# A change to a kernel

A Trainium2 kernel in raw Bass. Each change is traced through the code before it is run; then its result is given, and at the end why.

## The inputs

From the reference program:

~~~python
D_MODEL = 1024
BATCH = 1
SEQ = 2048
DEPTH = 1
MEM_LEN = 256
SB_HEADS = 4
SB_HEAD_DIM = 128
SB_WIDTH = SB_HEADS * SB_HEAD_DIM
Q_BLOCK = 128
POOL_WINDOWS = (2, 4, 8, 16)
POOL_GROUPS = 4
POOL_GROUP_DIM = 128
POOL_WIDTH = POOL_GROUPS * POOL_GROUP_DIM
LRU_BLOCKS = 8
LRU_BLOCK_DIM = 64
LRU_WIDTH = LRU_BLOCKS * LRU_BLOCK_DIM
CONV_WIDTH = 4
LRU_C = 8.0
XA_HEADS = 4
XA_HEAD_DIM = 128
XA_WIDTH = XA_HEADS * XA_HEAD_DIM
N_BRANCH = 4
BRANCH_WIDTH = 512
DN_ALPHA = (2 * DEPTH) ** 0.25
DN_BETA = (8 * DEPTH) ** -0.25
LN_EPS = 1e-5
SPLIT_SIZES = (SB_WIDTH, SB_WIDTH, SB_WIDTH, SB_WIDTH, POOL_WIDTH, POOL_WIDTH, LRU_WIDTH, LRU_WIDTH, XA_WIDTH, XA_WIDTH, N_BRANCH * D_MODEL)
IN_WIDTH = 10 * 512 + N_BRANCH * D_MODEL
kernel_name = 'hybrid_stickbreak_pool_rglru_memxattn'
_drawn_inputs = setup_inputs
def setup_inputs(seed: int = 0) -> dict:
    key = jax.random.key(seed)
    ks = jax.random.split(key, 20)
    f32 = jnp.float32
    nrm = lambda k, shape, fan_in, mult=1.0: jax.random.normal(k, shape, f32) * (fan_in ** -0.5) * mult
    x = jax.random.normal(ks[0], (BATCH, SEQ, D_MODEL), f32)
    mem = jax.random.normal(ks[1], (BATCH, MEM_LEN, D_MODEL), f32)
    w_in = nrm(ks[2], (DEPTH, D_MODEL, IN_WIDTH), D_MODEL)
    w_pool = nrm(ks[3], (DEPTH, POOL_GROUPS, POOL_GROUP_DIM, POOL_GROUP_DIM), POOL_GROUP_DIM)
    pool_scale = 1.0 + 0.02 * jax.random.normal(ks[4], (DEPTH, POOL_WIDTH), f32)
    conv_w = nrm(ks[5], (DEPTH, CONV_WIDTH, LRU_WIDTH), CONV_WIDTH)
    conv_b = 0.01 * jax.random.normal(ks[6], (DEPTH, LRU_WIDTH), f32)
    w_rg = nrm(ks[7], (DEPTH, LRU_BLOCKS, LRU_BLOCK_DIM, LRU_BLOCK_DIM), LRU_BLOCK_DIM)
    b_rg = 0.01 * jax.random.normal(ks[8], (DEPTH, LRU_WIDTH), f32)
    w_ig = nrm(ks[9], (DEPTH, LRU_BLOCKS, LRU_BLOCK_DIM, LRU_BLOCK_DIM), LRU_BLOCK_DIM)
    b_ig = 0.01 * jax.random.normal(ks[10], (DEPTH, LRU_WIDTH), f32)
    a_c = jax.random.uniform(ks[11], (DEPTH, LRU_WIDTH), f32, minval=0.9, maxval=0.999)
    sig = a_c ** (1.0 / LRU_C)
    lru_L = jnp.log(sig) - jnp.log1p(-sig)
    w_mem_kv = nrm(ks[12], (DEPTH, D_MODEL, 2 * XA_WIDTH), D_MODEL)
    w_branch = nrm(ks[13], (DEPTH, N_BRANCH, BRANCH_WIDTH, D_MODEL), BRANCH_WIDTH, DN_BETA)
    w_out = nrm(ks[14], (DEPTH, D_MODEL, D_MODEL), D_MODEL, DN_BETA)
    ln_g = 1.0 + 0.02 * jax.random.normal(ks[15], (DEPTH, D_MODEL), f32)
    ln_b = 0.02 * jax.random.normal(ks[16], (DEPTH, D_MODEL), f32)
    return {'x': x, 'mem': mem, 'w_in': w_in, 'w_pool': w_pool, 'pool_scale': pool_scale,
            'conv_w': conv_w, 'conv_b': conv_b, 'w_rg': w_rg, 'b_rg': b_rg, 'w_ig': w_ig, 'b_ig': b_ig,
            'lru_L': lru_L, 'w_mem_kv': w_mem_kv, 'w_branch': w_branch, 'w_out': w_out,
            'ln_g': ln_g, 'ln_b': ln_b}
def setup_inputs(seed=0):
    import zlib
    import numpy as np
    out = dict(_drawn_inputs(seed))
    spreads = {}
    factors = {'mem': 6.048,
     'pool_scale': 200.0,
     'conv_b': 200.0,
     'b_rg': 200.0,
     'b_ig': 200.0,
     'w_mem_kv': 5.701,
     'ln_g': 23.431,
     'ln_b': 23.421,
     'conv_w': 25.984,
     'w_rg': 64.0,
     'w_ig': 37.592,
     'lru_L': 44.536}
    for name, (base, spread) in spreads.items():
        noise = np.random.default_rng([zlib.crc32(name.encode()), seed]).standard_normal(out[name].shape)
        drawn = base * np.exp(spread * noise) if base else spread * noise
        out[name] = __import__('jax').numpy.asarray(drawn.astype(out[name].dtype))
    for name, factor in factors.items():
        out[name] = (out[name] * factor).astype(out[name].dtype)
    return out
~~~

## The kernel

This version passes the check below. Parts that the changes do not touch are left out, as marked.

~~~python
from contextlib import ExitStack
import concourse.bass as bass
from concourse import mybir
F32 = mybir.dt.float32
F32R = mybir.dt.float32r
ALU = mybir.AluOpType
ACT = mybir.ActivationFunctionType
AX_X = mybir.AxisListType.X
P = 128
SEQ = 2048
D = 1024
MEM = 256
HALVES = 2
T = SEQ // HALVES
C = 512
NC = T // C
KD = D // P
HEADS = 4
# ... lines 19 to 50 left out
HI_ORDER = ((0, 1, 2, 3, 4, 5, 10, 11, 6, 7, 8, 9, 12, 13), (4, 5, 0, 1, 10, 11, 2, 3, 6, 7, 8, 9, 12, 13))
LO_ORDER = ((0, 1, 2, 3, 4, 5, 6, 7, 8, 9, 10, 11, 12, 13), (4, 5, 0, 1, 2, 3, 6, 7, 8, 9, 10, 11, 12, 13))
BLOCKS = C // P
# ... lines 54 to 60 stand in the diff
        engine.wait_ge(semaphore, count)
def steps_of(half):
    out = []
    for c in range(NC):
        own = half * NC + c
        for k in range(own, -1, -1):
            for j in range(BLOCKS):
                out.append((c, k, j, C - P * (j + 1) if k == own else 0, k == own, k == 0))
    return out
STEPS = [steps_of(h) for h in range(HALVES)]
NS = [len(s) for s in STEPS]
ENDS = [[max(i for i, step in enumerate(s) if step[0] == c) for c in range(NC)] for s in STEPS]
ND = NC * BLOCKS
def first_step(half, h):
    return half * HEADS * NS[0] + h * NS[half]
def first_group(half, h):
    return first_step(half, h) // BLOCKS
def diagonals(half, h, s):
    return (half * HEADS + h) * ND + sum(step[4] for step in STEPS[half][:s + 1])
def filling(half, h):
# ... lines 81 to 94 stand in the diff
    l = g % PAIRS
    for name, first, n in (("head", 0, 0), ("merge", M0, 0), ("pool", POOL0, 1), ("merge", M1, 1), ("lru", LRU0, 2),
                           ("merge", M2, 2), ("xa", XA0, 3), ("merge", M3, 3)):
# ... lines 98 to 100 left out
def build(nc, xt, xrow, memt, w8, w4, wgate, wpool, prm, cst, ln_g, ln_b, out):
    with ExitStack() as ctx:
        base = (nc.sbuf_base + 31) // 32 * 32
        KIB = 1024
        def at(name, kib, shape, dt=F32):
            return nc.alloc_sbuf_tensor_at(name, [P] + shape, dt, offset=base + int(kib * KIB))
        def sem(name):
            return ctx.enter_context(nc.semaphore(name))
# ... lines 109 to 115 left out
        R = 148
        RC = R + 71.25
# ... lines 118 to 120 left out
        BRAW = [at(f"BRAW{i}", B + 2 * i, [KB, P]) for i in range(2)]
        BH = [at(f"BH{i}", B + 4 + 2 * i, [KB, P], F32R) for i in range(2)]
        BL = [at(f"BL{i}", B + 8 + 2 * i, [KB, P], F32R) for i in range(2)]
# ... lines 124 to 129 stand in the diff
        LHALO = at("LHALO", RC + 2.46875, [KB, 4])
        PHALO = at("PHALO", RC + 2.53125, [KB, HALO])
        SM = at("SM", RC + 2.78125, [32])
        SM2 = at("SM2", RC + 2.90625, [64])
        STATS = at("STATS", RC + 3.15625, [TB, 12])
        ST = [at(f"ST{i}", R + 4 * i, [T]) for i in range(3)]
        STL = [at(f"STL{i}", R + 4 * i, [T], F32R) for i in range(3)]
        KHT = [at(f"KHT{i}", R + 12 + 4 * i, [T], F32R) for i in range(2)]
# ... lines 138 to 147 stand in the diff
        YH = [at(f"YH{h}", R + k, [T], F32R) for h, k in enumerate((40, 32, 36, 44))]
        MB = [at(f"MB{i}", R + 60.25 + 4 * i, [T]) for i in range(2)]
        PS = [at(f"PS{i}", R + 32 + 4.0625 * i, [HALO + T]) for i in range(2)]
# ... lines 151 to 200 left out
        ZB, TB_ = [Z0, Z1], [JX, ACC]
# ... lines 202 to 204 left out
        w_raw, w_hi, s_raw = [sem(f"w_raw{i}") for i in range(2)], sem("w_hi"), sem("s_raw")
        a_lo, s_lo, t_lo = sem("a_lo"), sem("s_lo"), sem("t_lo")
        pr_done, cp_done, ad_done = sem("pr_done"), sem("cp_done"), sem("ad_done")
        x_in, t_raw, x_hi, x_lo = [sem(f"x_in{i}") for i in range(KD // 2)], sem("t_raw"), sem("x_hi"), sem("x_lo")
        big_raw = [sem(f"big_raw{k}") for k in range(FT)]
        c_in, c_made, exp_l, small = sem("c_in"), sem("c_made"), sem("exp_l"), sem("small")
        m_in = [sem(f"m_in{i}") for i in range(2)]
        mk_hi, mk_kept = sem("mk_hi"), sem("mk_kept")
        mk_done, mk_free, mv_done, mv_free = sem("mk_done"), sem("mk_free"), sem("mv_done"), sem("mv_free")
        q_kept, k_kept, v_kept, y_kept = sem("q_kept"), sem("k_kept"), sem("v_kept"), sem("y_kept")
        k_hi, k_lo, q_in, q_hi, q_lo = sem("k_hi"), sem("k_lo"), sem("q_in"), sem("q_hi"), sem("q_lo")
        k_in, v_in = [sem(f"k_in{i}") for i in range(2)], [sem(f"v_in{i}") for i in range(NV)]
# ... lines 217 to 223 stand in the diff
        branch_done, gate_sig, mu_done, merged = sem("branch_done"), sem("gate_sig"), sem("mu_done"), sem("merged")
        m_kept, mb_in, m_back = [sem(f"m_kept{i}") for i in range(2)], [sem(f"mb_in{i}") for i in range(2)], sem("m_back")
        pw_in, pw_hi, pw_lo = sem("pw_in"), sem("pw_hi"), sem("pw_lo")
        pl_f, pl_hi, pl_lo, mix_done = sem("pl_f"), sem("pl_hi"), sem("pl_lo"), sem("mix_done")
        gw_in, xc_act, xc_f = sem("gw_in"), sem("xc_act"), sem("xc_f")
        gates_done, l_sig, l_act = sem("gates_done"), sem("l_sig"), sem("l_act")
        l_var, l_root = sem("l_var"), sem("l_root")
        km_back, vm_back, xq_hi, xq_lo = sem("km_back"), sem("vm_back"), sem("xq_hi"), sem("xq_lo")
        sc_done, pt_hi, mx_done, ex_done = sem("sc_done"), sem("pt_hi"), sem("mx_done"), sem("ex_done")
        nm_done, tr_done, pt_done, xo_done = sem("nm_done"), sem("tr_done"), sem("pt_done"), sem("xo_done")
        wo_hi = sem("wo_hi")
        wo_dve, wo_pool = sem("wo_dve"), sem("wo_pool")
        mt_hi, mt_lod, mt_lop = sem("mt_hi"), sem("mt_lod"), sem("mt_lop")
        row_done, row_free, stat_done = sem("row_done"), sem("row_free"), sem("stat_done")
        xr_in, ln_in, var_done, std_done = [sem(f"xr_in{i}") for i in range(3)], sem("ln_in"), sem("var_done"), sem("std_done")
        inv_done, scaled, o_ready, o_rest = sem("inv_done"), sem("scaled"), sem("o_ready"), sem("o_rest")
        o_out = [sem(f"o_out{i}") for i in range(3)]
# ... lines 241 to 245 left out
        def y_count(half, n, h=KB):
            return half * NB * KB * NC + (n * KB + h) * NC
        def f_count(half, n, f=FT):
            return (half * NB + n) * FT + f
        def add_count(half, n, f=FT):
# ... lines 251 to 281 left out
        def _(sp):
# ... lines 283 to 315 left out
            def load_k(half, h, i):
# ... lines 317 to 319 left out
                wait_if(sp, z_done, BLOCKS * (n - 1))
                sp.dma_start(KC[n % 2][:].bitcast(F32), pk_k[h, :, k ^ 1]).then_inc(k_in[n % 2], 16)
            def load_v(half, h, i, u):
                n, k = 2 * (first_group(half, h) + i) + u, STEPS[half][BLOCKS * i][1]
                if i == 0 and u == 0:
                    sp.wait_ge(v_kept, 32 * (half * HEADS + h + 1))
                wait_if(sp, pv_done, n - NV + 1)
                first = BLOCKS * (k ^ 1) + 2 - 2 * u
                sp.dma_start(VC[n % NV][:].bitcast(F32), pk_v[h, :, first:first + 2]).then_inc(v_in[n % NV], 16)
            def piece(g, i):
                half, l = g // PAIRS, g % PAIRS
                head = l < 2 * HEADS
                if i == 1 and l + 1 < PAIRS and g != PAIRS:
                    load_w(g + 1, 1)
                elif i == 3 and head and l % 2:
                    keep_keys(g)
                elif i == 10 and head and l % 2 == 0:
                    keep_queries(g)
                elif i == 12 and l + 2 < PAIRS:
                    load_w(g + 2, 0)
                elif i == 13 and head and l % 2:
                    keep_values(g)
            def pair(g, after={}):
                for i in range(PIECES):
                    piece(g, i)
                    if i in after:
                        after[i]()
            def attention(half, h):
                ns, fill = NS[half], filling(half, h)
                for g, i in fill[:filled(half, h, -1)]:
                    piece(g, i)
                for s in range(ns + TAIL + 1):
                    if BLOCKS <= s and s % BLOCKS == 0 and s + BLOCKS < ns:
                        load_k(half, h, s // BLOCKS + 1)
                    if s in (ns, ns + 1) and h + 1 < HEADS:
                        load_k(half, h + 1, s - ns)
# ... lines 356 to 363 stand in the diff
            def load_merged(half, n, f):
                if f < 2:
                    wait_kept(sp, half, n - 1, f + 6)
# ... lines 367 to 405 left out
            def merge(half, n):
# ... lines 407 to 440 left out
                def load_out(ks, made):
                    for k in ks:
                        sp.wait_ge(pr_done, PRODUCTS * (g0 + 3) + made)
# ... lines 444 to 544 left out
        def _(pe):
# ... lines 546 to 555 left out
            ONE, SUMMED, TWO = (WH1, WL1), (WHS, WLS), (WH2, WL2)
            def piece(g, i, ks=(0, 1)):
                a, c, d = J[g % 2], J[(g + 1) % 2], J[2]
                half, l = g // PAIRS, g % PAIRS
                if l == 0:
                    pe.wait_ge(x_lo, NU * half + LO_ORDER[half].index(i) + 1)
                if ks[0]:
                    pass
                elif i == 0:
                    pe.wait_ge(a_lo, g + 1)
                    wait_if(pe, ad_done, 4 * (g - 1) + 2)
                    if 2 <= l <= 2 * HEADS and l % 2 == 0:
                        pe.wait_ge(v_blk, 2 * (half * HEADS + l // 2))
                    if l == 0 and half:
                        pe.wait_ge(row_free, 2 * TB * (half - 1) + 11)
                elif i == 2:
                    pe.wait_ge(s_lo, 2 * g + 1)
                    wait_if(pe, ad_done, 4 * (g - 1) + 3)
                    wait_if(pe, cp_done, 4 * (g - 1) + 4)
                elif i == 4:
                    wait_if(pe, ad_done, 4 * (g - 1) + 4)
                    if g == 0:
                        pe.wait_ge(mk_free, HEADS)
                elif i == 6:
                    pe.wait_ge(cp_done, 4 * g + 1)
                elif i == 8:
                    pe.wait_ge(s_lo, 2 * g + 2)
                    pe.wait_ge(cp_done, 4 * g + 2)
                elif i == 10:
                    pe.wait_ge(cp_done, 4 * g + 3)
                elif i == 12:
                    pe.wait_ge(t_lo, g + 1)
                    pe.wait_ge(ad_done, 4 * g + 1)
                to, w, w0 = ((a, ONE, 0), (c, SUMMED, 0), (d, ONE, 4), (a, SUMMED, 4), (c, SUMMED, 8), (a, SUMMED, 12),
                             (d, TWO, 0))[i // 2]
                mm = block_product(to, w, w0 + i % 2 * 2, i, i in (0, 2, 4, 12), ks)
                if ks[-1] == 0:
                    return
                if i % 2:
                    mm.then_inc(pr_done, 1)
                if l < 2 * HEADS and l % 2 and i in (10, 12):
                    turn(g, 0 if i == 10 else 1)
# ... lines 598 to 631 left out
            def scores(half, h, s):
                gs = first_step(half, h) + s
                c, k, j, a, diag, end = STEPS[half][s]
# ... lines 635 to 642 left out
                wait_if(pe, share_done, gs - 1)
# ... lines 644 to 646 left out
            def turned(half, h, s):
                gs = first_step(half, h) + s
                c, k, j, a, diag, end = STEPS[half][s]
                pe.wait_ge(w_done, gs + 1)
                wait_if(pe, wt_lo, gs - 1)
                for b in range(j + 1 if diag else BLOCKS):
                    at_ = C - P * (b + 1)
                    mm = nc.tensor.transpose(TB_[gs % 2][:, b * P:(b + 1) * P], W[gs % NW][:, at_:at_ + P], IDENT[:])
                mm.then_inc(wt_done, 1)
            def values(half, h, i):
                n = first_group(half, h) + i
                c, k, j, a, diag, end = STEPS[half][BLOCKS * i]
                if diag:
                    wait_if(pe, y_f, y_count(half, 0, h) + c)
                pe.wait_ge(wt_lo, BLOCKS * (n + 1))
                for b in range(BLOCKS):
                    u, q = 2 * n + b // 2, P * b if diag else 0
# ... lines 664 to 666 left out
                    mm = pass3(OB[:, q:C], (v[:, 1 - b % 2, 0, :], v[:, 1 - b % 2, 1, :]),
                               (WTH[:, b, q:C], WTL[:, b, q:C]), diag and b == 0)
                    if b % 2:
                        mm.then_inc(pv_done, 1)
            def attention(half, h):
                ns, fill = NS[half], filling(half, h)
                for g, i in fill[:filled(half, h, -1)]:
                    piece(g, i)
# ... lines 675 to 686 stand in the diff
                    pe.wait_ge(b_lo, f_count(half, n, f) + 1)
                    wait_if(pe, mu_done, f_count(half, n, f) - 1)
                    for k in range(KB):
# ... lines 690 to 758 left out
            for half in range(HALVES):
# ... lines 760 to 782 left out
                for t in range(TB - 2):
                    r = half * 2 * TB + 2 * t
                    if t == 0:
# ... lines 786 to 788 left out
                        for part in range(2):
                            pe.wait_ge(wo_dve, half * 6 + 4 * part + 2)
                            part_of(0, part, range(6))
                        pe.wait_ge(mt_lod, half * 3 + 2)
                        for part in range(2):
                            part_of(0, part, (6, 7)).then_inc(row_done, 1)
# ... lines 795 to 799 left out
                    for part in range(2):
                        if t == 2:
                            pe.wait_ge(mu_done, f_count(half, NB - 1))
                        if t >= 4:
                            pe.wait_ge(row_free, r + part - 7)
                        part_of(t, part, range(KD)).then_inc(row_done, 1)
                for part in range(2):
                    for t in (TB - 2, TB - 1):
                        if part == 0:
                            pe.wait_ge(mt_lop, half * 6 + t - 1)
                        pe.wait_ge(row_free, half * 2 * TB + 2 * t + part - 7)
                        part_of(t, part, range(KD)).then_inc(row_done, 1)
        @block.scalar
        def _(act):
# ... lines 814 to 817 left out
            def first_tile(g):
# ... lines 819 to 822 left out
                nc.scalar.copy(WH1[:], RAW[0][:]).then_inc(w_hi, 1)
            def sums_of(g, second):
# ... lines 825 to 827 left out
                nc.scalar.copy(WHS[:, k, :], SR[:, k, :]).then_inc(w_hi, 1)
            def second_tile(g):
                act.wait_ge(w_raw[1], 16 * (g + 1))
                wait_if(act, pr_done, PRODUCTS * g)
                nc.scalar.copy(WH2[:], RAW[1][:, 4:8, :]).then_inc(w_hi, 1)
# ... lines 833 to 837 left out
            def room(g, p):
# ... lines 839 to 852 left out
                elif kind == "merge" and n == 0:
# ... lines 854 to 858 left out
                    elif p:
                        act.wait_ge(left_done, S_END[half])
# ... lines 861 to 889 left out
            def shared(g, p, c, bank, made):
                act.wait_ge(pr_done, PRODUCTS * g + made)
                nc.scalar.copy(dest(g)[p][:, c * C:(c + 1) * C], J[(g + bank) % 2][:]).then_inc(cp_done, 1)
            def piece(g, i):
                last = g % PAIRS == PAIRS - 1
                if i == 0 and g != PAIRS:
                    second_tile(g)
                    sums_of(g, True)
                elif i == 1:
                    room(g, 0)
                    shared(g, 0, 0, 0, 1)
                elif i == 2 and g % PAIRS < 2 * HEADS and g % 2:
                    split_keys(g)
                elif i == 3:
                    room(g, 1)
                    shared(g, 1, 1, 1, 2)
                elif i == 5 and not last:
                    first_tile(g + 1)
                elif i == 7:
                    shared(g, 0, 1, 0, 4)
                    if quiet(g + 1):
                        sums_of(g + 1, False)
                elif i == 9 and not last and not quiet(g + 1):
                    sums_of(g + 1, False)
                elif i == 11:
                    shared(g, 1, 0, 0, 6)
                if g % PAIRS < 2 * HEADS and g % 2 and i in (10, 12):
                    values_hi(g, 0 if i == 10 else 1)
            def values_hi(g, part):
                hh = g // PAIRS * HEADS + g % PAIRS // 2
                act.wait_ge(v_tr, 2 * hh + part + 1)
                nc.scalar.copy(STL[(hh + 2) % 3][:, part * C:(part + 1) * C], J[(g + 1) % 2][:]).then_inc(v_hi, 1)
            def split_keys(g):
# ... lines 923 to 928 left out
                nc.scalar.copy(KHT[h % 2][:], ST[(half * HEADS + h + 1) % 3][:]).then_inc(k_hi, 1)
# ... lines 930 to 934 left out
            def silu_of(half, n, h, g, raw):
                wait_if(act, branch_done, f_count(half, n - 1) if n else half * NB * FT)
                act.wait_ge(ad_done, 4 * g + 4)
                nc.scalar.activation(Y[h if n else 2 + h % 2][:], raw, ACT.Tanh, scale=0.5).then_inc(sig, 1)
            def unit_hi(half, u):
# ... lines 940 to 959 left out
                nc.scalar.copy(hi, raw).then_inc(x_hi, 1)
            def keys_of(h):
                act.wait_ge(mk_done, h + 1)
                nc.scalar.copy(KMA[0][:, h, :], KBANK[h][:, 0:MEM]).then_inc(mk_hi, 1)
# ... lines 964 to 974 left out
            for dst, col, n in ((IDENT, C_ID, P), (NEVER, C_NEVER, P)):
                nc.scalar.copy(dst[:], CRAW[:, col:col + n]).then_inc(c_made, 1)
            nc.scalar.copy(COUNT[:].rearrange("p a b -> p (a b)"), CRAW[:, C_CNT:C_ALL]).then_inc(c_made, 1)
            unit_hi(0, 4)
            unit_hi(0, 5)
            def shares(half, h, s):
                gs = first_step(half, h) + s
                c, k, j, a, diag, end = STEPS[half][s]
                act.wait_ge(z_done, gs + 1)
# ... lines 984 to 990 stand in the diff
                gs = first_step(half, h) + s
                c, k, j, a, diag, end = STEPS[half][s]
                n = j + 1 if diag else BLOCKS
                act.wait_ge(wt_done, gs + 1)
                wait_if(act, pv_done, 2 * (gs // BLOCKS))
                nc.scalar.copy(WTH[:, 0:n, j * P:(j + 1) * P], TB_[gs % 2][:, 0:n * P].rearrange("p (b q) -> p b q", q=P)
                               ).then_inc(wt_hi, 1)
# ... lines 998 to 1010 left out
            def attention(half, h):
                ns, fill = NS[half], filling(half, h)
# ... lines 1013 to 1016 left out
                silu_of(half, 0, h, half * PAIRS + 2 * h + 1, ST[(half * HEADS + h) % 3][:])
                for g, i in fill[:filled(half, h, -1)]:
                    piece(g, i)
# ... lines 1020 to 1027 stand in the diff
                        for g, i in fill[filled(half, h, s - 2):filled(half, h, s - 1)]:
                            piece(g, i)
            def split_b(half, n, f):
                act.wait_ge(b_raw[f % 2], 16 * (f_count(half, n, f) // 2 + 1))
# ... lines 1032 to 1038 left out
                nc.scalar.copy(BH[f % 2][:], BRAW[f % 2][:]).then_inc(b_hi, 1)
            def gate(g, p):
                act.wait_ge(ad_done, 4 * g + 2 + 2 * p)
                d = dest(g)[p]
                nc.scalar.activation(d, d, ACT.Tanh, scale=0.5).then_inc(gate_sig, 1)
            def split_y(half, n, heads=range(KB)):
# ... lines 1045 to 1051 left out
                for h in heads:
                    nc.scalar.copy(YH[h][:], Y[h][:]).then_inc(y_hi, 1)
            def split_out(half, k):
                act.wait_ge(big_raw[k], 16 * (half + 2))
                act.wait_ge(pr_done, PRODUCTS * PAIRS * (half + 1))
                nc.scalar.copy(WO[k // 4][0][:, :, (k % 4) * P:(k % 4 + 1) * P], OR[k][:]).then_inc(wo_hi, 1)
# ... lines 1058 to 1089 left out
            def pooled(half, h):
# ... lines 1091 to 1093 left out
                nc.scalar.copy(PLH[:], PS[POOL_OUT[h]][:, HALO:]).then_inc(pl_hi, 1)
# ... lines 1095 to 1097 left out
            def pool_weights(half):
                act.wait_ge(pw_in, 16 * (half + 1))
                nc.scalar.copy(WPH[:], WPR[:]).then_inc(pw_hi, 1)
            def pool_silu(half, h):
                silu_of(half, 1, h, half * PAIRS + POOL0 + h, PG[h % 2][:])
            def first_tap(half, h):
                hh, xc, LU = half * HEADS + h, XC[h % 2], LU_[h % 2]
                act.wait_ge(ad_done, 4 * (half * PAIRS + LRU0 + h) + 2)
                if half:
                    nc.scalar.copy(LU[:, 0:4], LHALO[:, h, :]).then_inc(xc_act, 1)
# ... lines 1108 to 1110 left out
                nc.scalar.copy(LHALO[:, h, :], LU[:, T:T + 4]).then_inc(xc_act, 1)
# ... lines 1112 to 1131 left out
            def decays(half, h):
# ... lines 1133 to 1138 left out
                nc.scalar.activation(LT[:], r, ACT.Tanh, scale=nsp, bias=nsp).then_inc(l_act, 1)
                nc.scalar.activation(LA[:], r, ACT.Exp, scale=nsp, bias=nsp).then_inc(l_act, 1)
                act.wait_ge(l_act, 3 * hh + 2)
                nc.scalar.activation(r, r, ACT.Exp, scale=once, bias=once).then_inc(l_act, 1)
            def root(half, h):
# ... lines 1144 to 1146 left out
                nc.scalar.activation(r, r, ACT.Sqrt, scale=-ROOT_UP).then_inc(l_root, 1)
# ... lines 1148 to 1161 left out
            def memory_turned(half, h):
                hh = half * HEADS + h
                wait_if(act, xo_done, NC * hh)
                for c in range(NC):
                    for m in range(MEM // P):
# ... lines 1167 to 1169 left out
                        nc.scalar.copy(PTH[c][:, m, :], BR[c][m][:]).then_inc(pt_hi, 1)
            def memory_silu(half, h):
                silu_of(half, 3, h, half * PAIRS + XA0 + h, AG[h % 2][:])
            for half in range(HALVES):
# ... lines 1174 to 1180 left out
                else:
# ... lines 1182 to 1186 left out
                    def exponential_of_rates():
                        act.wait_ge(small, 2)
                        table(SET_EXP_TANH)
                        nc.scalar.activation(SM[:, KB:2 * KB], SM[:, 0:KB], ACT.Exp, scale=-1.0).then_inc(exp_l, 1)
# ... lines 1191 to 1218 left out
                def split_rows(t, ks):
# ... lines 1220 to 1225 left out
                    nc.scalar.copy(MH[t % 2][:, ks, :], MERGED[:, ks, t * P:(t + 1) * P]).then_inc(mt_hi, 1)
# ... lines 1227 to 1260 left out
        def _(dve):
# ... lines 1262 to 1300 left out
            def summed(g, j):
                p, c = j // 2, (j + 1) // 2 % 2
                made, copied = ((3, 1), (5, 3), (6, 4), (7, 4))[j]
                bank = (J[2], J[(g + 1) % 2], J[g % 2], J[2])[j]
                dve.wait_ge(pr_done, PRODUCTS * g + made)
# ... lines 1306 to 1308 left out
            def turned(g, part):
                hh = g // PAIRS * HEADS + g % PAIRS // 2
                t = slice(part * C, (part + 1) * C)
                dve.wait_ge(v_hi, 2 * hh + part + 1)
# ... lines 1313 to 1339 left out
            def piece(g, i):
                l = g % PAIRS
                if i == 1:
                    if g != PAIRS:
                        rest_of_second(g)
                    if g == 0:
                        rest_of_sums(g, True)
                if i == 3 and l < 2 * HEADS and l % 2:
                    rest_keys(g)
                if i in (5, 9, 11, 13):
                    summed(g, (5, 9, 11, 13).index(i))
                if 2 <= l <= M0:
                    if i in (6, 7):
                        rest_of_first(g + 1, (i - 6,))
                elif i == (9 if l < 2 else 6) and l + 1 < PAIRS and l != M2 + 1 and not quiet(g + 1):
                    rest_of_first(g + 1)
                if i == 9 and quiet(g + 1):
                    rest_of_sums(g + 1, False)
                if l < 2 * HEADS and l % 2 and i in (10, 12):
                    turned(g, 0 if i == 10 else 1)
# ... lines 1360 to 1364 left out
            def silu(half, n, h, raw):
                dve.wait_ge(sig, (half * NB + n) * KB + h + 1)
                y = Y[h if n else 2 + h % 2][:]
                V_.scalar_tensor_tensor(y, y, 1.0, raw, ALU.add, ALU.mult).then_inc(sil, 1)
# ... lines 1369 to 1405 left out
            def decay_rates():
# ... lines 1407 to 1411 left out
                link(V_.tensor_tensor(t, e, r, ALU.mult))
                link(V_.tensor_tensor(u, t, t, ALU.mult))
                link(V_.memset(acc, 1.0 / 19.0))
                for k in range(17, 0, -2):
                    link(V_.tensor_tensor(acc, acc, u, ALU.mult))
                    link(V_.tensor_scalar(acc, acc, 1.0 / k, None, ALU.add))
                link(V_.tensor_tensor(acc, acc, t, ALU.mult))
                link(V_.tensor_scalar(acc, acc, -2.0 * LRU_C, None, ALU.mult))
                link(V_.tensor_scalar(e, L, 0.0, LRU_C, ALU.min, ALU.mult))
                link(V_.tensor_tensor(PRM[:, :, P_NSP], acc, e, ALU.add))
                link(V_.tensor_scalar(PRM[:, :, P_NSPH], PRM[:, :, P_NSP], 0.5, None, ALU.mult))
                link(V_.tensor_scalar(PRM[:, :, P_BR:P_BI + 1], PRM[:, :, P_BR:P_BI + 1], 0.5, None, ALU.mult))
                link(V_.memset(HSTATE[:], 0.0))
            def masked(half, h, s):
                gs = first_step(half, h) + s
                a = STEPS[half][s][3]
                dve.wait_ge(z_done, gs + 1)
                z = ZB[gs % 2][:, a:a + P]
                V_.tensor_tensor(z, z, NEVER[:], ALU.add).then_inc(z_masked, 1)
            def remainder(half, h, s):
# ... lines 1432 to 1441 stand in the diff
                n, q = j + 1 if diag else BLOCKS, slice(j * P, (j + 1) * P)
                dve.wait_ge(wt_hi, gs + 1)
                wait_if(dve, pv_done, 2 * (gs // BLOCKS))
                V_.tensor_tensor(WTL[:, 0:n, q], TB_[gs % 2][:, 0:n * P].rearrange("p (b q) -> p b q", q=P),
                                 WTH[:, 0:n, q].bitcast(F32), ALU.subtract).then_inc(wt_lo, 1)
            def output(half, h, c):
                dve.wait_ge(pv_done, 2 * (first_group(half, h) + (ENDS[half][c] + 1) // BLOCKS))
                dve.wait_ge(sil, half * NB * KB + h + 1)
                y = Y[2 + h % 2][:, c * C:(c + 1) * C]
                V_.tensor_tensor(y, OB[:], y, ALU.mult).then_inc(y_f, 1)
            def rest_queries(half, h):
                dve.wait_ge(q_hi, half * HEADS + h + 1)
                V_.scalar_tensor_tensor(QL[:], QR[:], SCALE, QH[:].bitcast(F32), ALU.mult, ALU.subtract
                                        ).then_inc(q_lo, 1)
            def attention(half, h):
                ns, fill = NS[half], filling(half, h)
# ... lines 1458 to 1461 left out
                for g, i in fill[:filled(half, h, -1)]:
                    piece(g, i)
                for s in range(ns + TAIL + 1):
                    if 1 <= s <= ns:
# ... lines 1466 to 1473 stand in the diff
                        for g, i in fill[filled(half, h, s - 2):filled(half, h, s - 1)]:
                            piece(g, i)
            def gated(half, n, f):
# ... lines 1477 to 1480 left out
                for c in range(NC):
                    s = slice(c * C, (c + 1) * C)
                    to = GT[f % 4][:, s] if n else MB[f % 2][:, s]
                    mm = V_.scalar_tensor_tensor(to, GT[f % 4][:, s], 1.0, BR[f % 2][c][:], ALU.add, ALU.mult)
# ... lines 1485 to 1574 left out
            def variance(half, h):
# ... lines 1576 to 1578 left out
                V_.scalar_tensor_tensor(r, r, 1.0, LT[:], ALU.add, ALU.mult).then_inc(l_var, 1)
# ... lines 1580 to 1592 left out
            def recurred(half, h):
                dve.wait_ge(sil, (half * NB + 2) * KB + h + 1)
                for c in range(NC):
                    s = slice(c * C, (c + 1) * C)
                    V_.tensor_tensor(Y[h][:, s], LT[:, s], Y[h][:, s], ALU.mult).then_inc(y_f, 1)
# ... lines 1598 to 1606 left out
            def memory_norm(half, h):
                hh = half * HEADS + h
                for c in range(NC):
# ... lines 1610 to 1612 left out
                    for t in range(C // P):
                        V_.tensor_scalar(PR[c][:, t, :], PR[c][:, t, :], SM[:, m + 12 + t:m + 13 + t], None,
                                         ALU.mult).then_inc(nm_done, 1)
# ... lines 1616 to 1629 left out
            def memory_output(half, h):
                hh = half * HEADS + h
                for c in range(NC):
# ... lines 1633 to 1635 left out
                    V_.tensor_tensor(y, BR[1][c][:], y, ALU.mult).then_inc(y_f, 1)
# ... lines 1637 to 1642 left out
            def residual(half, t, part):
# ... lines 1644 to 1646 left out
                V_.scalar_tensor_tensor(RES[t % 3][:, s], RES[t % 3][:, s], ROWS_UP * ALPHA, ROWS[(2 * t + part) % 8][:],
                                        ALU.mult, ALU.add).then_inc(row_free, 1)
                dve.wait_ge(row_free, n)
                V_.bn_stats(STATS[:, t, 6 * part:6 * part + 6], RES[t % 3][:, s]).then_inc(stat_done, 1)
# ... lines 1651 to 1659 left out
            def normed(half, t):
# ... lines 1661 to 1665 left out
                V_.scalar_tensor_tensor(RES[t % 3][:, 0:n], RES[t % 3][:, 0:n], ln[:, L_INV:L_INV + 1], LNB[:, 0:n],
                                        ALU.mult, ALU.add).then_inc(o_ready, 1)
            for half in range(HALVES):
# ... lines 1669 to 1682 left out
                else:
# ... lines 1684 to 1690 left out
                                             VMA[0][:, :, m, :].bitcast(F32), ALU.subtract).then_inc(mv_free, 1)
                    pair(g0, {1: lambda: [unit_lo(0, u) for u in (8, 9)],
                              5: lambda: [unit_lo(0, u) for u in (10, 11, 12, 13)], 9: memory_values_rest})
# ... lines 1694 to 1699 stand in the diff
                if half == 0:
                    decay_rates()
                merge(half, 0)
# ... lines 1703 to 1754 left out
        def _(pool):
            G_ = nc.gpsimd
            def rest_of_first(g):
                pool.wait_ge(w_hi, 4 * g + 1)
                pool.wait_ge(a_lo, g)
                G_.tensor_tensor(WL1[:], RAW[0][:], WH1[:].bitcast(F32), ALU.subtract).then_inc(a_lo, 1)
            def sum_raw(g, j):
# ... lines 1762 to 1767 left out
                G_.tensor_tensor(SR[:, 4 * j:4 * j + 4], a, b, op).then_inc(s_raw, 1)
# ... lines 1769 to 1777 left out
            def piece(g, i):
                l = g % PAIRS
                apart = 2 <= l <= M0
                if i in (1, 2) and apart:
                    rest_of_sums(g, True, (i - 1,))
                elif i == 1 and l:
                    rest_of_sums(g, True)
                if l + 1 == PAIRS:
                    return
                if i == (4 if l else 5):
                    sum_raw(g + 1, 0)
                elif i == 6 and quiet(g + 1):
                    rest_of_first(g + 1)
                elif i == 7:
                    sum_raw(g + 1, 1)
                elif i == 9:
                    sum_raw(g + 1, 2)
                    if not quiet(g + 1) and not apart:
                        rest_of_sums(g + 1, False)
                elif i == 10 and apart:
                    rest_of_sums(g + 1, False, (0,))
                elif i == 11:
                    if apart:
                        rest_of_sums(g + 1, False, (1,))
                    sum_raw(g + 1, 3)
            def pair(g, after={}):
                for i in range(PIECES):
                    piece(g, i)
                    if i in after:
                        after[i]()
            def weights(half, h, s):
                gs = first_step(half, h) + s
                c, k, j, a, diag, end = STEPS[half][s]
# ... lines 1811 to 1823 stand in the diff
                    piece(g, i)
                for s in range(ns + TAIL + 1):
                    if 1 <= s <= ns:
                        weights(half, h, s - 1)
                    if s:
                        for g, i in fill[filled(half, h, s - 2):filled(half, h, s - 1)]:
                            piece(g, i)
            def rest_b(half, n, f):
# ... lines 1832 to 1834 left out
                G_.tensor_tensor(BL[f % 2][:], BRAW[f % 2][:], BH[f % 2][:].bitcast(F32), ALU.subtract).then_inc(b_lo, 1)
            def add(half, f):
# ... lines 1837 to 1839 left out
                G_.tensor_tensor(MERGED[:, f, :], MB[f % 2][:], GT[f % 4][:], ALU.add).then_inc(merged, 1)
# ... lines 1841 to 1863 left out
            def pooled(half, h):
                pool.wait_ge(pl_hi, half * HEADS + h + 1)
                G_.tensor_tensor(PLL[:], PS[POOL_OUT[h]][:, HALO:], PLH[:].bitcast(F32), ALU.subtract).then_inc(pl_lo, 1)
            def pool_weights(half):
                pool.wait_ge(pw_hi, half + 1)
                G_.tensor_tensor(WPL[:], WPR[:], WPH[:].bitcast(F32), ALU.subtract).then_inc(pw_lo, 1)
            def rest_out(half, k):
# ... lines 1871 to 1873 left out
                G_.tensor_tensor(lo, OR[k][:], hi.bitcast(F32), ALU.subtract).then_inc(wo_pool, 1)
# ... lines 1875 to 1878 left out
            def finish_last():
                pool.wait_ge(scaled, 1)
                r = RES[(TB - 1) % 3][:, LAST:D]
                G_.tensor_tensor(r, r, LNB[:, LAST:D], ALU.add).then_inc(o_rest, 1)
            for half in range(HALVES):
# ... lines 1884 to 1898 left out
                for t in range(2, TB):
# ... lines 1900 to 1909 left out
                    elif t == 5:
                        pool.wait_ge(w_hi, 4 * (g0 + PAIRS) + 3)
                        G_.tensor_tensor(WL2[:], RAW[1][:, 4:8, :], WH2[:].bitcast(F32), ALU.subtract).then_inc(t_lo, 1)
# ... lines 1913 to 1960 left out
~~~

## The check

Each version is built for the chip and then run in the instruction-level simulator with its race detector on. The run must end, and the outputs must be finite and agree with the reference within bounds. A version can fail by a data race, a semaphore race, a deadlock, NaN or inf, wrong values, a read of memory that it has not written, or a refusal by the build. The simulator fills memory that was never written with NaN and refuses most reads of bytes that still belong to an earlier tile.

## Change 1, to the kernel above

~~~diff
--- before.py
+++ after.py
@@ -54,7 +54,7 @@
 NW, NV = 3, 3
 KEPT = 4
 LAST = 768
-TURN, TAIL = 2, 3
+TURN, TAIL = 2, 4
 LEAD = 4
 def wait_if(engine, semaphore, count):
     if count > 0:
@@ -81,14 +81,16 @@
     g0 = half * PAIRS
     pairs = [g0 + 2 * h + 2, g0 + 2 * h + 3] if h + 1 < HEADS else [g0 + M0]
     return [(g, i) for g in pairs for i in range(PIECES)]
+def with_values(s):
+    return s >= TAIL and (s - TAIL) % BLOCKS == BLOCKS - 1
+def share_of(half, s):
+    return 0 if with_values(s) else 2 if half and (s < TURN or s >= NS[half]) else 1
 def halves_filled(half, h, s):
     n = 2 * PIECES * (2 if h + 1 < HEADS else 1)
-    if not half:
-        return 2 * min(n // 2, LEAD + (n // 2 - LEAD) * (s + 1) // (NS[half] + TAIL))
-    if h + 1 == HEADS:
-        lead = 2 * LEAD + 2 * min(s + 1, TAIL)
-        return min(n, lead + (n - 2 * (LEAD + TAIL)) * max(s + 1 - TAIL, 0) // NS[half])
-    return min(n, 2 * LEAD + (n - 2 * LEAD) * (s + 1) // (NS[half] + TAIL))
+    whole = sum(share_of(half, t) for t in range(NS[half] + TAIL))
+    part = sum(share_of(half, t) for t in range(min(s + 1, NS[half] + TAIL)))
+    made = 2 * LEAD + (n - 2 * LEAD) * part // whole
+    return made if half else made // 2 * 2
 def filled(half, h, s):
     return halves_filled(half, h, s) // 2
 def stage_of(g):
@@ -124,6 +126,7 @@
         IDENT = at("IDENT", RC, [P])
         NEVER = at("NEVER", RC + 0.5, [P])
         LEFT = at("LEFT", RC + 1, [2, BLOCKS])
+        ONE = at("ONE", RC + 1.0625, [1])
         COUNT = at("COUNT", RC + 2, [len(WINDOWS), HALO])
         PRM = at("PRM", RC + 2.25, [KB, P_ALL])
         HSTATE = at("HSTATE", RC + 2.40625, [KB])
@@ -138,10 +141,10 @@
         QH = at("QH", R + 20, [T], F32R)
         QL = at("QL", R + 24, [T], F32R)
         QR = at("QR", R + 24, [T])
-        GR = [at(f"GR{i}", R + 28 + 2 * i, [C]) for i in range(NW)]
-        W = [at(f"W{i}", R + 34 + 2 * i, [C]) for i in range(NW)]
-        WTH = at("WTH", R + 40, [BLOCKS, C], F32R)
-        KC = [at(f"KC{i}", R + 48 + 4 * i, [2, C], F32R) for i in range(2)]
+        GR = [at(f"GR{i}", R + 28 + 2.0078125 * i, [C + 1]) for i in range(NW)]
+        W = [at(f"W{i}", R + 34.0234375 + 2 * i, [C]) for i in range(NW)]
+        WTH = at("WTH", R + 40.0234375, [BLOCKS, C], F32R)
+        KC = [at(f"KC{i}", R + 48.03125 + 4 * i, [2, C], F32R) for i in range(2)]
         WTL = at("WTL", R + 56.03125, [BLOCKS, C], F32R)
         VC = [at(f"VC{i}", R + 64.03125 + 2 * i, [2, 2, P], F32R) for i in range(NV)]
         GT = [ST[1], ST[2], ST[0], at("GT3", R + 28, [T])]
@@ -217,7 +220,7 @@
         y_back = sem("y_back")
         v_tr, v_hi, v_blk = sem("v_tr"), sem("v_hi"), sem("v_blk")
         z_done, z_masked, rest_done, share_done = sem("z_done"), sem("z_masked"), sem("rest_done"), sem("share_done")
-        scan_done, w_done, left_done = sem("scan_done"), sem("w_done"), sem("left_done")
+        scan_done, w_done, left_done, one_made = sem("scan_done"), sem("w_done"), sem("left_done"), sem("one_made")
         wt_done, wt_hi, wt_lo, pv_done = sem("wt_done"), sem("wt_hi"), sem("wt_lo"), sem("pv_done")
         sig, sil, y_f, y_hi, y_lo = sem("sig"), sem("sil"), sem("y_f"), sem("y_hi"), sem("y_lo")
         b_raw, b_hi, b_lo = [sem(f"b_raw{i}") for i in range(2)], sem("b_hi"), sem("b_lo")
@@ -356,8 +359,10 @@
                     if s == 1 and h in (1, 2):
                         sp.wait_ge(y_f, y_count(half, 0, h))
                         sp.dma_start(pk_y[h - 1], Y[h + 1][:]).then_inc(y_kept, 16)
-                    if s < ns and s % BLOCKS in (0, BLOCKS - 1):
-                        load_v(half, h, s // BLOCKS, int(s % BLOCKS > 0))
+                    if s < ns and s % BLOCKS == 1:
+                        load_v(half, h, s // BLOCKS, 0)
+                    elif 0 < s <= ns and s % BLOCKS == 0:
+                        load_v(half, h, s // BLOCKS - 1, 1)
                     if s:
                         for g, i in fill[filled(half, h, s - 2):filled(half, h, s - 1)]:
                             piece(g, i)
@@ -675,12 +680,12 @@
                 for s in range(ns + TAIL + 1):
                     if s < ns:
                         scores(half, h, s)
-                    if TAIL <= s < ns + TAIL and (s - TAIL) % BLOCKS == BLOCKS - 1:
+                    if with_values(s) and s < ns + TAIL:
                         values(half, h, (s - TAIL) // BLOCKS)
+                    for k in range(halves_filled(half, h, s - 1), halves_filled(half, h, s)):
+                        piece(*fill[k // 2], (k % 2,))
                     if 0 <= s - TURN < ns:
                         turned(half, h, s - TURN)
-                    for k in range(halves_filled(half, h, s - 1), halves_filled(half, h, s)):
-                        piece(*fill[k // 2], (k % 2,))
             def branch(half, n, i):
                 for p in range(2):
                     f = 2 * i + p
@@ -984,7 +989,13 @@
                 if diag:
                     act.wait_ge(z_masked, diagonals(half, h, s))
                 wait_if(act, left_done, gs - NW + 1)
-                nc.scalar.activation(GR[gs % NW][:, a:C], ZB[gs % 2][:, a:C], ACT.Sigmoid, scale=-1.0).then_inc(rest_done, 1)
+                if diag:
+                    act.wait_ge(one_made, 1)
+                else:
+                    act.wait_ge(left_done, gs - BLOCKS + 1)
+                nc.scalar.copy(GR[gs % NW][:, a:a + 1], ONE[:] if diag else LEFT[:, (gs // BLOCKS - 1) % 2, j:j + 1])
+                nc.scalar.activation(GR[gs % NW][:, a + 1:C + 1], ZB[gs % 2][:, a:C], ACT.Sigmoid, scale=-1.0
+                                     ).then_inc(rest_done, 1)
                 wait_if(act, wt_done, gs - NW + 1)
                 nc.scalar.activation(W[gs % NW][:, a:C], ZB[gs % 2][:, a:C], ACT.Sigmoid).then_inc(share_done, 1)
             def turned_hi(half, h, s):
@@ -1020,8 +1031,8 @@
                 for s in range(ns + TAIL + 1):
                     if s < ns:
                         shares(half, h, s)
-                    if 0 <= s - TURN < ns:
-                        turned_hi(half, h, s - TURN)
+                    if 0 <= s - TURN - 1 < ns:
+                        turned_hi(half, h, s - TURN - 1)
                     if s == ns and h + 1 < HEADS:
                         load_queries(half, h + 1)
                     if s:
@@ -1432,10 +1443,8 @@
                 gs = first_step(half, h) + s
                 c, k, j, a, diag, end = STEPS[half][s]
                 dve.wait_ge(rest_done, gs + 1)
-                if not diag:
-                    dve.wait_ge(left_done, gs - BLOCKS + 1)
-                g = GR[gs % NW][:, a:C]
-                V_.tensor_tensor_scan(g, g, g, 1.0 if diag else LEFT[:, (gs // BLOCKS - 1) % 2, j:j + 1], ALU.mult, ALU.min).then_inc(scan_done, 1)
+                g = GR[gs % NW][:, a + 1:C + 1]
+                V_.tensor_tensor_scan(g, g, g, GR[gs % NW][:, a:a + 1], ALU.mult, ALU.min).then_inc(scan_done, 1)
             def turned_lo(half, h, s):
                 gs = first_step(half, h) + s
                 c, k, j, a, diag, end = STEPS[half][s]
@@ -1466,8 +1475,8 @@
                         remainder(half, h, s - 1)
                     if s < ns and STEPS[half][s][4]:
                         masked(half, h, s)
-                    if 0 <= s - TURN < ns:
-                        turned_lo(half, h, s - TURN)
+                    if 0 <= s - TURN - 1 < ns:
+                        turned_lo(half, h, s - TURN - 1)
                     if s == ENDS[half][0] + TAIL + 1:
                         output(half, h, 0)
                     if s:
@@ -1694,6 +1703,8 @@
                     pair(g0 + 1)
                 dve.wait_ge(mk_kept, 64)
                 dve.wait_ge(c_made, CONSTANTS)
+                if half == 0:
+                    V_.memset(ONE[:], 1.0).then_inc(one_made, 1)
                 for h in range(HEADS):
                     attention(half, h)
                 output(half, HEADS - 1, 1)
@@ -1811,13 +1822,8 @@
                 n, r, w = gs // BLOCKS, GR[gs % NW], W[gs % NW]
                 pool.wait_ge(share_done, gs + 1)
                 pool.wait_ge(scan_done, gs + 1)
-                made = G_.tensor_tensor(w[:, a + 1:C], w[:, a + 1:C], r[:, a:C - 1], ALU.mult)
-                if not diag:
-                    pool.wait_ge(left_done, gs - BLOCKS + 1)
-                    made = G_.tensor_tensor(w[:, 0:1], w[:, 0:1], LEFT[:, (n - 1) % 2, j:j + 1], ALU.mult)
-                made.then_inc(w_done, 1)
-                wait_if(pool, w_done, gs - BLOCKS + 1)
-                G_.tensor_copy(LEFT[:, n % 2, j:j + 1], r[:, C - 1:C]).then_inc(left_done, 1)
+                G_.tensor_tensor(w[:, a:C], w[:, a:C], r[:, a:C], ALU.mult).then_inc(w_done, 1)
+                G_.tensor_copy(LEFT[:, n % 2, j:j + 1], r[:, C:C + 1]).then_inc(left_done, 1)
             def attention(half, h):
                 ns, fill = NS[half], filling(half, h)
                 for g, i in fill[:filled(half, h, -1)]:
~~~

### Trace

1. The diff, in order.
 - `TAIL` goes 3 to 4. `with_values`, `share_of` and a new `halves_filled` set the pace of the fill pieces.
 - New `ONE` at RC+1.0625, one float.
 - `GR` gains a column (C+1); `W`, `WTH` and `KC` move by 24, 24 and 32 bytes.
 - New semaphore `one_made`.
 - SP: `load_v` u=0 moves to s%4==1, u=1 to the next s%4==0.
 - PE: fill pieces now come before `turned`.
 - ACT: a copy into `GR[a]` from `ONE` or `LEFT`; the sigmoid lands in a+1..C; `turned_hi` is one trip later.
 - DVE: the scan takes its initial value from `GR[a]`; `turned_lo` is one trip later; a memset of `ONE`.
 - Pool: one product over a:C, the copy of `r[:, C:C+1]`, and two waits removed.

2. Space. `GR` tiles hold 513*4 = 2052 bytes at a 2056-byte pitch, so they end below R+28 plus 6168 bytes, which is R+34.0234375, where `W` starts. `W` takes 6 KiB to 40.0234375 and `WTH` 8 KiB to 48.0234375. `KC` runs from 48.03125 to 56.03125, exactly the start of the unmoved `WTL`. `LEFT` is 32 bytes and ends at RC+1.03125; `ONE` takes 4 bytes at RC+1.0625, and the next printed tile is `COUNT` at RC+2. No printed attention tiles overlap, apart from `QR` on `QL` and each `STL` on its `ST`, which already shared their bytes. The tiles of lines 151 to 200 are left out.

3. Do shifted tiles meet later overlays in a new way? `GR1` now reaches 12 bytes past R+32, into `YH[1]`, and `W2` reaches 24 bytes past R+40, into `YH[0]`. `YH[1]` already covered `GR2`, and `YH[0]` already covered `WTH`, read by the last `values`. NS is 12 and 28, so the last steps are gs 47 and 159. `GR1` is last used at 46 and 157, before `GR2`'s 47 and 158. `W2` is last read by a transpose that precedes the last `values` on PE. For `GR1` and `W2`, an order for the older overlap covers the new bytes; the waits of `split_y` are left out.

4. Arithmetic. Formerly `w[a+1:C]` met `r[a:C-1]`, and `w[0]` met `LEFT` on non-diagonal steps. Now `r[a]` is the seed and `r[a+1+i]` the old `r[a+i]`. The product over a:C gives the same pairs, with `w[a]` times 1.0 on a diagonal. `LEFT` receives `r[C]`, formerly `r[C-1]`. The values agree.

5. Who writes `GR[a]` before the scan reads it? The ACT copy carries no increment; the following sigmoid increments `rest_done`. The Trainium skill's PSUM page says ScalarE's queue is strict FIFO and an engine-attached update fires on completion. The old Pool code relied on the same form: its first `tensor_tensor` had no increment, the second carried `w_done`. The scan waits `rest_done` gs+1, which follows the copy. The copy and sigmoid write disjoint columns. The [P,1] seed lies outside the scan's output.

6. `LEFT` and the removed waits. ACT waits `left_done` gs-3 before a non-diagonal read, and gs-2 for the `GR` slot before the copy. Pool writes `LEFT[n%2, j]` at gs after `share_done` gs+1. The earlier reader of that half was ACT's copy at gs-4, already complete. The removed Pool wait protected Pool's own read, now gone. `GR` reuse needs both Pool reads of gs-3: the product precedes the copy that increments `left_done`. Closed.

7. `ONE`. DVE memsets it in half 0 before `attention`, with `one_made`; every diagonal ACT step waits for 1. PE's own local `ONE` is a tuple inside another function and does not shadow ACT's.

8. Turn pipeline, head with ns=12. Step 3 is transposed at PE trip 5, split at trip 6 on ACT and DVE, and used by `values` at trip 7. At ACT trip 7 `turned_hi(4)` waits `pv_done` for group 0, issued by PE trip 7 before its `turned(5)`. `turned(5)` waits `wt_lo` for step 3, done in trip 6. ACT `shares(s)` waits for `turned(s-3)`, PE trip s-1. At the end, `values` runs at s=ns+3 and `turned_hi` at ns+2, inside the loop. `output` c=0 comes at s=8 (16 in half 1); the next diagonal `values` are at 11 (19). No cycle.

9. Pieces now precede `turned`: can PE wait in trip s-1 for a piece that ACT or DVE serves only in trip s? ACT's trip s starts with `shares(s)`, which needs that trip's `turned`, so such a need would hang. In half 0 `with_values` is true at 7, 11, 15, so whole = 13. Filled pieces run 4,5,7,9,11,13,15,16,18,20,22,24,26,28, at most 2 per trip. In half 1 whole = 30 and at most 4 halves fall in a trip. The shortest printed need is i=10 on `cp_done` 4g+3, made by ACT at i=7, three pieces back. With k=2p ≤ h0+3, floor(h0/2) ≥ p-2, so p-3 is served. The others are five or more back. Closed.

10. `turn` at i=10 writes the bank that `values_hi` reads, J[(g+1)%2], last filled at i=9 and emptied by DVE at i=9. That may be one piece back; its waits are left out. In half 0 pieces 23 and 24 of the fill fall in different trips (22 to 24, then 24 to 26). In half 1 the counts at s=27..30 are 46, 49, 52, 56. The turn falls at half 49 in trip 29, after trip 28 brought the count to 49, so piece 23 is already served. The second turn, half 53 in trip 30, starts from 52, so pieces up to 25 are served. Even the strict reading holds.

11. `load_v`. Relative to a head's first n0, s=1 loads n0, s=4 n0+1, s=5 n0+2, s=8 n0+3. The last needs `pv_done` n0+1, made at PE trip 7, and is used at trip 11. At s=ns the final u=1 needs `values` of trip ns-1. In half 1 `load_k` at s=8 is issued first and is used at 12. At s=ns, SP has passed 22 (half 0) or 23 (half 1) pieces, beyond `keep_keys` at index 17. `v_kept` is awaited at s=1 of the next head, after `keep_values`.

12. Weighing: no fault follows from the printed lines. The riskiest access is DVE's read of `GR[a]` behind an uncounted ACT copy, closed by `dve.wait_ge(rest_done, gs + 1)` with ScalarE's FIFO order. The remaining doubt is a deadlock from the reordered fill, or an overlay in left-out lines. The forecast is a pass.

Verdict before the run: it passes the check (chance of passing: 85 in 100).

### Result

The version was refused by the build.

~~~text
AssertionError: SBUF tensor GR1_132 offset=183432 not aligned to 32
  line 1964, in kernel: build(nc, *args, out)
  line 144, in build: GR = [at(f"GR{i}", R + 28 + 2.0078125 * i, [C + 1]) for i in range(NW)]
  line 108, in at: return nc.alloc_sbuf_tensor_at(name, [P] + shape, dt, offset=base + int(kib * KIB))
~~~

## Trying a fix

The build refuses `GR1` because its offset, 183432, is no multiple of 32. `GR0` starts at R+28, or 180224 bytes past the aligned `base`; the pitch 2.0078125 KiB is 2056 bytes, which is 64*32+8, so `GR1` is 8 bytes off. The changed `GR` line sets this off. `W` and `WTH`, both moved by 0.0234375 KiB, would be refused next, 24 bytes off. `KC` at +32 bytes is aligned. A repair must keep 513 columns and end at the unmoved `WTL`, R+56.03125, only 32 bytes beyond the old layout. Three separate tiles padded to 2080 bytes need 96 extra bytes and would push `WTL` and `VC` into unprinted neighbours. One tile of three 2052-byte rows takes 6156 bytes, inside 6176. `W` and `WTH` then move by 32 bytes.

~~~diff
--- before.py
+++ after.py
@@ -142,7 +142,8 @@
         QL = at("QL", R + 24, [T], F32R)
         QR = at("QR", R + 24, [T])
-        GR = [at(f"GR{i}", R + 28 + 2.0078125 * i, [C + 1]) for i in range(NW)]
-        W = [at(f"W{i}", R + 34.0234375 + 2 * i, [C]) for i in range(NW)]
-        WTH = at("WTH", R + 40.0234375, [BLOCKS, C], F32R)
+        GR_ROWS = at("GR", R + 28, [NW, C + 1])
+        GR = [GR_ROWS[:, i, :] for i in range(NW)]
+        W = [at(f"W{i}", R + 34.03125 + 2 * i, [C]) for i in range(NW)]
+        WTH = at("WTH", R + 40.03125, [BLOCKS, C], F32R)
         KC = [at(f"KC{i}", R + 48.03125 + 4 * i, [2, C], F32R) for i in range(2)]
         WTL = at("WTL", R + 56.03125, [BLOCKS, C], F32R)
~~~

All printed attention tiles now start on multiples of 32: `GR` ends 6156 bytes past R+28, `W` starts at 6176, `WTH` ends where `KC` starts. Slicing a row view again has a precedent in `dest(g)[p]`, which is both passed whole and sliced. The new risks are an unprinted use of `GR` that needs a tensor handle, 8 more bytes of `W` and `WTH` over later overlays, and a fault in the new pace that the refusal hid. A pass is more likely. Chance of passing: 84 in 100.

The patched version passed the check.

The pass confirms that the layout builds and runs clean; the patched version was not run on a chip. It cures the fault for the check and gives up nothing of the change. "would be refused next" is false of `W` and `WTH`: `GR2`, 16 bytes off, comes first. The "must" about ending at `WTL` is too strong: moving `WTL` and `VC` by 64 bytes might serve, and the "unprinted neighbours" are a guess at left-out lines.

## Why change 1 failed

A tensor placed through `at` must start at a multiple of 32 bytes. The rule comes from the assertion, and the code anticipates it by rounding the base: `(nc.sbuf_base + 31) // 32 * 32`. Before the change `GR` had a 2 KiB pitch, and `W` and `WTH` began at whole KiB, so each start was aligned. A row inside a tensor is no placed tensor, and the rule does not bind its start.

On a chip. The build refuses this version, so no program exists and nothing reaches a chip.

The trace in hindsight. Step 2 went wrong. It worked out "a 2056-byte pitch" and starts at "R+34.0234375" and 40.0234375, then asked only whether tiles overlap and concluded "No printed attention tiles overlap." It assumed that any byte offset is a legal start. Step 12 carried this into "no fault follows from the printed lines".

The printed code pointed at the rule. `base` is rounded to 32 bytes, and the passing kernel's printed fractional offsets, such as `RC + 2.46875`, `RC + 2.40625` and `4.0625 * i`, are whole multiples of 0.03125 KiB, which is 32 bytes. Neither 2.0078125 nor 0.0234375 is. Three of the changed lines break the pattern, while `KC` and `ONE` in the same diff keep it.

The counts in steps 3, 9 and 11 (12 and 28 steps, 13 and 30 shares, 22 and 23 pieces) hold on recount, but they did not decide this result, because the build stopped first. Step 9's "The others are five or more back" passes over PE's printed wait on `v_blk` at i=0. Its count, two per odd pair, fits the turns at i=10 and i=12 of the pair before, so the need is likely about two pieces back; the lines that increment `v_blk` are left out. That wait falls in the lead pieces before the loop, so the step's conclusion is not upset by it. The patched version keeps the new pace and order of the pieces, and its run ended without a deadlock.

To carry over. When a change gives tensors placed by `alloc_sbuf_tensor_at` new offsets or a new pitch, reduce each start modulo 32 bytes as well as checking overlap. A row padded by one element inside a list of separately placed tensors can shift every start after the first off its alignment.
